# A change to a kernel

A Trainium2 kernel in Tile. Each change is traced through the code before it is run; then its result is given, and at the end why.

## The reference

~~~python
import jax, jax.numpy as jnp
from jax import lax
import numpy as np
D_MODEL = 1024
BATCH = 1
SEQ = 1024
DEPTH = 2
N_HEADS = 16
N_KV_HEADS = 2
HEAD_DIM = 64
GROUP = N_HEADS // N_KV_HEADS
ROT_DIM = HEAD_DIM // 4
ROPE_THETA = 500000.0
WINDOW = 128
BLOCK = 128
CONV_CH = D_MODEL // 2
CONV_WIDTH = 31
D_FF = -(-(8 * D_MODEL) // (3 * 256)) * 256
EPS = 1e-6
Q_W = N_HEADS * HEAD_DIM
KV_W = N_KV_HEADS * HEAD_DIM
IN_W = Q_W + 2 * KV_W + 2 * CONV_CH + 2 * D_MODEL
SPLITS = tuple(int(s) for s in np.cumsum([Q_W, KV_W, KV_W, CONV_CH, CONV_CH, D_MODEL])[:])
kernel_name = "hybrid_swa_sink_conformer_gated"
def rmsnorm(x, g):
    xf = x.astype(jnp.float32)
    y = xf * lax.rsqrt(jnp.mean(xf * xf, axis=-1, keepdims=True) + EPS)
    return (y * g.astype(jnp.float32)).astype(x.dtype)
def layernorm(x, g, b):
    xf = x.astype(jnp.float32)
    mu = jnp.mean(xf, axis=-1, keepdims=True)
    var = jnp.mean(jnp.square(xf - mu), axis=-1, keepdims=True)
    y = (xf - mu) * lax.rsqrt(var + EPS)
    return (y * g.astype(jnp.float32) + b.astype(jnp.float32)).astype(x.dtype)
def rope_tables(seq):
    inv_freq = ROPE_THETA ** (-jnp.arange(0, ROT_DIM, 2, dtype=jnp.float32) / ROT_DIM)
    ang = jnp.arange(seq, dtype=jnp.float32)[:, None] * inv_freq[None, :]
    return jnp.cos(ang), jnp.sin(ang)
def partial_rope(x, cos, sin):
    half = ROT_DIM // 2
    c = cos[None, :, None, :].astype(x.dtype)
    s = sin[None, :, None, :].astype(x.dtype)
    x1, x2, xp = x[..., :half], x[..., half:ROT_DIM], x[..., ROT_DIM:]
    return jnp.concatenate([x1 * c - x2 * s, x2 * c + x1 * s, xp], axis=-1)
def sliding_window_attention(q, k, v, sinks):
    B, T = q.shape[0], q.shape[1]
    nb = T // BLOCK
    qb = q.reshape(B, nb, BLOCK, N_KV_HEADS, GROUP, HEAD_DIM)
    def band(t):
        tp = jnp.pad(t, ((0, 0), (BLOCK, 0), (0, 0), (0, 0)))
        tp = tp.reshape(B, nb + 1, BLOCK, N_KV_HEADS, HEAD_DIM)
        return jnp.concatenate([tp[:, :-1], tp[:, 1:]], axis=2)
    kb, vb = band(k), band(v)
    scale = HEAD_DIM ** -0.5
    s = jnp.einsum('bnqkgd,bnskd->bnkgqs', qb, kb,
                   preferred_element_type=jnp.float32) * scale
    qi = jnp.arange(BLOCK)[:, None]
    sj = jnp.arange(2 * BLOCK)[None, :]
    rel = qi + BLOCK - sj
    kpos = jnp.arange(nb)[:, None, None] * BLOCK - BLOCK + sj
    mask = (rel >= 0) & (rel < WINDOW) & (kpos >= 0)
    s = jnp.where(mask[None, :, None, None], s, -jnp.inf)
    sink = sinks.astype(jnp.float32).reshape(N_KV_HEADS, GROUP)[None, None, :, :, None, None]
    m = jnp.maximum(jnp.max(s, axis=-1, keepdims=True), sink)
    p = jnp.exp(s - m)
    p = p / (jnp.sum(p, axis=-1, keepdims=True) + jnp.exp(sink - m))
    o = jnp.einsum('bnkgqs,bnskd->bnqkgd', p.astype(v.dtype), vb)
    return o.reshape(B, T, N_HEADS * HEAD_DIM)
def conformer_conv(u, ug, w_dw, b_dw, ln_g, ln_b, w_pw):
    a = u * jax.nn.sigmoid(ug)
    y = lax.conv_general_dilated(
        a, w_dw[:, None, :].astype(a.dtype), window_strides=(1,),
        padding=[(CONV_WIDTH - 1, 0)],
        dimension_numbers=('NWC', 'WIO', 'NWC'),
        feature_group_count=CONV_CH) + b_dw.astype(a.dtype)
    y = layernorm(y, ln_g, ln_b)
    y = jax.nn.silu(y)
    return jnp.einsum('btc,cd->btd', y, w_pw)
def setup_inputs(seed: int = 0) -> dict:
    key = jax.random.key(seed)
    ks = jax.random.split(key, 16)
    f32 = jnp.float32
    def nrm(k, shape, scale):
        return jax.random.normal(k, shape, f32) * scale
    return {
        "x": nrm(ks[0], (BATCH, SEQ, D_MODEL), 1.0),
        "norm_mix": 1.0 + nrm(ks[1], (DEPTH, D_MODEL), 0.02),
        "w_in": nrm(ks[2], (DEPTH, D_MODEL, IN_W), D_MODEL ** -0.5),
        "q_norm": 1.0 + nrm(ks[3], (DEPTH, HEAD_DIM), 0.02),
        "k_norm": 1.0 + nrm(ks[4], (DEPTH, HEAD_DIM), 0.02),
        "sinks": nrm(ks[5], (DEPTH, N_HEADS), 0.5),
        "conv_w": nrm(ks[6], (DEPTH, CONV_WIDTH, CONV_CH), CONV_WIDTH ** -0.5),
        "conv_b": nrm(ks[7], (DEPTH, CONV_CH), 0.02),
        "conv_ln_g": 1.0 + nrm(ks[8], (DEPTH, CONV_CH), 0.02),
        "conv_ln_b": nrm(ks[9], (DEPTH, CONV_CH), 0.02),
        "w_conv_out": nrm(ks[10], (DEPTH, CONV_CH, D_MODEL), CONV_CH ** -0.5),
        "w_out": nrm(ks[11], (DEPTH, D_MODEL, D_MODEL), D_MODEL ** -0.5),
        "norm_ffn": 1.0 + nrm(ks[12], (DEPTH, D_MODEL), 0.02),
        "w_gate_up": nrm(ks[13], (DEPTH, D_MODEL, 2 * D_FF), D_MODEL ** -0.5),
        "w_down": nrm(ks[14], (DEPTH, D_FF, D_MODEL), D_FF ** -0.5),
    }
def reference(x, norm_mix, w_in, q_norm, k_norm, sinks, conv_w, conv_b, conv_ln_g,
              conv_ln_b, w_conv_out, w_out, norm_ffn, w_gate_up, w_down):
    B, T = x.shape[0], x.shape[1]
    cos, sin = rope_tables(T)
    for l in range(DEPTH):
        h = rmsnorm(x, norm_mix[l])
        proj = jnp.einsum('btd,de->bte', h, w_in[l])
        q, k, v, u, ug, ga, gb = jnp.split(proj, SPLITS, axis=-1)
        q = q.reshape(B, T, N_HEADS, HEAD_DIM)
        k = k.reshape(B, T, N_KV_HEADS, HEAD_DIM)
        v = v.reshape(B, T, N_KV_HEADS, HEAD_DIM)
        q = partial_rope(rmsnorm(q, q_norm[l]), cos, sin)
        k = partial_rope(rmsnorm(k, k_norm[l]), cos, sin)
        a_out = sliding_window_attention(q, k, v, sinks[l])
        c_out = conformer_conv(u, ug, conv_w[l], conv_b[l], conv_ln_g[l],
                               conv_ln_b[l], w_conv_out[l])
        merged = jax.nn.sigmoid(ga) * a_out + jax.nn.sigmoid(gb) * c_out
        x = x + jnp.einsum('btd,de->bte', merged, w_out[l])
        h2 = rmsnorm(x, norm_ffn[l])
        gu = jnp.einsum('btd,df->btf', h2, w_gate_up[l])
        g, up = jnp.split(gu, 2, axis=-1)
        x = x + jnp.einsum('btf,fd->btd', jax.nn.silu(g) * up, w_down[l])
    return x
_drawn_inputs = setup_inputs
def setup_inputs(seed=0):
    import zlib
    import numpy as np
    out = dict(_drawn_inputs(seed))
    spreads = {}
    factors = {'norm_mix': 4.544,
     'q_norm': 8.0,
     'k_norm': 8.0,
     'sinks': 28.707,
     'conv_b': 3.132,
     'conv_ln_g': 5.149,
     'conv_ln_b': 5.727,
     'norm_ffn': 2.893}
    for name, (base, spread) in spreads.items():
        noise = np.random.default_rng([zlib.crc32(name.encode()), seed]).standard_normal(out[name].shape)
        drawn = base * np.exp(spread * noise) if base else spread * noise
        out[name] = __import__('jax').numpy.asarray(drawn.astype(out[name].dtype))
    for name, factor in factors.items():
        out[name] = (out[name] * factor).astype(out[name].dtype)
    return out
~~~

## The kernel

This version passes the check below. Parts that the changes do not touch are left out, as marked.

~~~python
import heapq
import itertools
from contextlib import ExitStack
import numpy as np
import concourse.bass as bass
import concourse.tile as tile
from concourse import mybir
from concourse.masks import make_identity
from concourse._compat import with_exitstack
F32 = mybir.dt.float32
F32R = mybir.dt.float32r
U32 = mybir.dt.uint32
AF = mybir.ActivationFunctionType
ALU = mybir.AluOpType
AX = mybir.AxisListType
PSUM = bass.MemoryType.PSUM
DRAM = bass.MemoryType.DRAM
P = 128
T = 1024
D = 1024
DEPTH = 2
KD = D // P
NB = T // P
HD = 64
NH = 16
CC = 4
CW = 31
DFF = 2816
NF = DFF // P
EPS = 1e-6
NEG = -1.0e30
HALF = 512
V_GM = 0
V_GF = 8
V_GQ = 16
V_GK = 20
V_CB = 21
V_LG = 25
V_LB = 29
V_CWT = 33
V_SK = V_CWT + CC * CW
V_IN = V_SK + NH
NV = V_IN + 4 * 8
W_Q, W_K, W_V, W_U, W_UG, W_GA, W_GB = 0, 8, 9, 10, 14, 18, 26
@with_exitstack
def trunk(ctx, tc, xT, win, wcv, wout, wgu, wdn, vecs, cosT, sinT, cosQ, sinQ, outT):
    nc = tc.nc
    def pool(name, bufs=1, space=None, stack=None, side=None):
        kw = dict(name=name, bufs=bufs, reuse_waits="tile")
        if side is not None:
            kw["side"] = side
        if space is not None:
            kw["space"] = space
        if space is DRAM:
            kw.pop("reuse_waits")
        return (stack or ctx).enter_context(tc.tile_pool(**kw))
# ... lines 57 to 62 left out
    ident = cst.tile([P, P], F32, name="ident")
    make_identity(nc, ident)
    onesD = cst.tile([P, 1], F32, name="onesD")
    nc.gpsimd.memset(onesD, 1.0 / D)
    onesC = cst.tile([P, 1], F32, name="onesC")
    nc.gpsimd.memset(onesC, 1.0 / HALF)
    onesmat = cst.tile([P, P], F32, name="onesmat")
    nc.gpsimd.memset(onesmat, 1.0)
    meanmat = cst.tile([P, P], F32, name="meanmat")
    nc.gpsimd.memset(meanmat, 1.0 / HALF)
    blk1 = cst.tile([P, 2], F32, name="blk1")
# ... lines 74 to 76 left out
    mprev = cst.tile([P, P], F32, name="mprev")
# ... lines 78 to 80 left out
    mneg = cst.tile([P, P], F32, name="mneg")
# ... lines 82 to 84 left out
    mhalf = cst.tile([P, 16], F32, name="mhalf")
    nc.gpsimd.memset(mhalf, -0.5)
    vec = []
    for l in range(DEPTH):
        v = cst.tile([P, NV], F32, name=f"vec{l}")
# ... lines 90 to 94 left out
    for l in range(DEPTH):
        for j in INPROJ:
            wseq.append((win[l, j], KD * P))
        for i in range(8):
# ... lines 99 to 104 left out
    def fetch(limit=len(wseq)):
        limit = min(limit, wends[part[0]])
        while given[2] < limit and given[2] <= given[0] + AHEAD + 1:
            src, n = wseq[given[2]]
            raw = wp.tile([P, n], F32, tag="raw", bufs=WRAW, name="raw")
# ... lines 110 to 112 left out
        while given[1] < given[2] and given[1] <= given[0] + AHEAD:
            n = wseq[given[1]][1]
            raw = raws.pop(0)
            wh = wp.tile([P, n], F32R, tag="wh", bufs=WHI, name="wh")
            wl = wp.tile([P, n], F32R, tag="wl", bufs=WLO, name="wl")
# ... lines 118 to 121 left out
    def next_w():
        fetch()
        given[0] += 1
        return ready.pop(0)
    fw = fq = actd = tdn = sdn = None
    pieces = []
    def piece(src, n=HALF, eng=None):
        hi = fw.tile([P, n], F32R, tag="phi", bufs=NPC, name="phi")
        nc.scalar.copy(hi, src)
        lo = fw.tile([P, n], F32R, tag="plo", bufs=NPC, name="plo")
        (eng or nc.gpsimd).tensor_tensor(out=lo, in0=src, in1=hi.bitcast(F32), op=ALU.subtract)
        return hi, lo
    def wraw(src, n=KD * P):
        r = fw.tile([P, n], F32, tag="fraw", bufs=NRAW, name="fraw")
        nc.sync.dma_start(r, src)
        return r
    def fsum():
        return fw.tile([P, HALF], F32, tag="fs", bufs=4, name="fs")
    def stream(l):
        c0, c1 = slice(0, HALF), slice(HALF, 2 * HALF)
        sub = lambda o, a, b, op=ALU.subtract: nc.vector.tensor_tensor(out=o, in0=a, in1=b, op=op)
        for i, f in enumerate(FORD):
            g, u = wraw(wgu[l, f]), wraw(wgu[l, NF + f])
            if i < NCL:
# ... lines 146 to 163 left out
        for _, (a, ac), (b, bc) in DOWN:
            for p in range(NG):
                r = fw.tile([P, D], F32, tag="fraw", bufs=NRAW, name="fraw")
# ... lines 167 to 170 left out
    def ahead(n):
        while len(pieces) < n:
            p = next(fstream, None)
            if p is None:
                return
            pieces.append(p)
    def next_p():
        ahead(PAHEAD)
        return pieces.pop(0)
# ... lines 180 to 182 left out
    def at(when, fn):
        heapq.heappush(events, (when, next(serial), fn))
    def after(n, fn):
        at(clock[0] + n, fn)
    busy = set()
    turn = [0]
    def when_free(bank, n, fn):
        def go():
            if bank in busy:
                after(0.25, go)
            else:
                fn()
        after(n, go)
    def tick():
        clock[0] += 1
        while events and events[0][0] <= clock[0]:
            heapq.heappop(events)[2]()
    def flush():
        while events:
            heapq.heappop(events)[2]()
    def mm3(ps, w, wc, x, first, last, ns=(0, 1)):
        wh, wl = w
        xh, xl = x
        for j, (a, b) in enumerate(((wh, xh), (wh, xl), (wl, xh))):
            for n in ns:
                sl = slice(n * HALF, (n + 1) * HALF)
                nc.tensor.matmul(ps[:, sl], a[:, wc], b[:, sl],
                                 start=first and j == 0, stop=last and j == 2)
    def pstile(wide=False):
        turn[0] = (turn[0] + 1) % 3 if wide else 0
        if wide and turn[0] == 2:
            return psm.tile([P, 4, 2 * P], F32, tag="S", bufs=1, name="ps").rearrange("p a b -> p (a b)")
        return psm.tile([P, T], F32, tag="ps", bufs=2, name="ps")
    def ps_pT(name):
        return psm.tile([P, HALF], F32, tag="pT", bufs=1, name=name)
    def ps_o(name):
        return psm.tile([P, HALF], F32, tag="po", bufs=1, name=name)
    def dense(xs, wide=False):
        w = next_w()
        ps = pstile(wide)
        n = len(xs)
        for k in range(n):
            mm3(ps, w, slice(k * P, (k + 1) * P), xs[k], k == 0, k == n - 1)
            if k < n - 1:
                tick()
        return ps
    def t4(name):
        return tp.tile([P, T], F32, tag="t4", bufs=T4, name=name)
    def pair(tag_i):
        h = hlp.tile([P, T], F32R, tag="hl", bufs=16, name=f"h{tag_i}")
        l_ = hlp.tile([P, T], F32R, tag="hl", bufs=16, name=f"l{tag_i}")
        return h, l_
    def split_plain(x, i):
        h, l_ = pair(i)
        nc.scalar.copy(h, x)
        nc.vector.tensor_tensor(out=l_, in0=x, in1=h.bitcast(F32), op=ALU.subtract)
        return h, l_
    def split_g(x, g, i):
        h, l_ = pair(i)
        nc.scalar.activation(h, x, AF.Copy, scale=g)
        nc.vector.scalar_tensor_tensor(out=l_, in0=x, scalar=g, in1=h.bitcast(F32),
                                       op0=ALU.mult, op1=ALU.subtract)
        return h, l_
    def sumsq(acc, x, e, first=False, add=None):
        sq = acc if e == 0 else t4("sq")
        if first:
            nc.gpsimd.tensor_tensor(out=sq, in0=x, in1=x, op=ALU.mult)
        else:
            nc.scalar.activation(sq, x, AF.Square)
        if e > 0:
            (add or nc.gpsimd).tensor_tensor(out=acc, in0=acc, in1=sq, op=ALU.add)
    def tokmean(pss, acc, ones):
        for b in range(NB):
            nc.tensor.matmul(pss[:, b:b + 1], acc[:, b * P:(b + 1) * P], ones, start=True, stop=True)
        return pss[:, 0:NB]
    def rsqrt_eps(pss, out):
        tmp = sm.tile([P, NB], F32, tag="rse", name="rse")
        nc.vector.tensor_scalar(out=tmp, in0=pss, scalar1=1.0, scalar2=EPS, op0=ALU.mult, op1=ALU.add)
        nc.gpsimd.tensor_tensor(out=out, in0=tmp, in1=mhalf[:, 0:NB], op=ALU.pow)
        return tmp
    def diag(r):
        dg = t4("dg")
        nc.vector.tensor_tensor(out=dg.rearrange("p (b c) -> p b c", b=NB),
                                in0=ident.unsqueeze(1).broadcast_to([P, NB, P]),
                                in1=r.unsqueeze(2).broadcast_to([P, NB, P]), op=ALU.mult)
        return dg
    def bcast_half(pb, dg, out, n):
        sl = slice(n * HALF, (n + 1) * HALF)
        nc.tensor.matmul(pb, onesmat, dg[:, sl], start=True, stop=True)
        nc.scalar.copy(out[:, sl], pb)
    xsp = None
    for l in range(DEPTH):
        vl = vec[l]
        def V(c, n=1):
            return vl[:, c:c + n]
# ... lines 278 to 280 left out
        if l == 0:
# ... lines 282 to 288 left out
            xin = [ip.tile([P, T], F32, name=f"xi{e}") for e in range(KD)]
# ... lines 290 to 303 left out
        e64 = mp.tile([P, NB], F32, name="e64")
        R = mp.tile([P, T], F32, name="R")
        lsum = mp.tile([P, T], F32, name="lsum")
        yd = [dp.tile([P, T], F32, name=f"yd{l}_{c}") for c in range(CC)]
        zd = [dp.tile([P, T], F32, name=f"zd{l}_{c}") for c in range(CC)]
        mA = [dp.tile([P, T], F32, name=f"mA{l}_{i}") for i in range(8)]
        sB = [dp.tile([P, T], F32, name=f"sB{l}_{i}") for i in range(8)]
        qr = [dp.tile([2, 2, 8, 8, T], F32, name=f"qr{l}_{g}") for g in range(2)]
        qn = [dp.tile([2, 3 * P, T], F32, name=f"qn{l}_{g}") for g in range(2)]
        att = ExitStack()
        ap_ = pool("ap", 1, None, att)
        def norm_a():
            rtok = sm.tile([P, NB], F32, tag="rtok", name="rtok")
            msx = rsqrt_eps(tokmean(ps_o("pss"), acc, onesD), rtok)
            nc.vector.tensor_scalar(out=e64, in0=msx, scalar1=HD * EPS, scalar2=None, op0=ALU.mult)
            dg = diag(rtok)
            [when_free('pT', 3 + 2 * n, lambda n=n: bcast_half(ps_pT("pb"), dg, R, n)) for n in range(2)]
        def inproj():
            return dense(xs)
        def tables(cos, sin):
            ts = [ap_.tile([P, T], F32, tag="A", bufs=AB, name=n) for n in ("ct", "st_")]
            nc.sync.dma_start(ts[0], cos)
            nc.sync.dma_start(ts[1], sin)
            return ts
        def rope(src, swaps, ts):
            rot = t4("rot")
            if len(swaps) > 2:
                nc.gpsimd.memset(rot, 0.0)
            for o, i, n in swaps:
                nc.sync.dma_start(rot[o:o + n], src[i:i + n])
            nc.gpsimd.tensor_tensor(out=src, in0=src, in1=ts[0], op=ALU.mult)
            nc.gpsimd.tensor_tensor(out=rot, in0=rot, in1=ts[1], op=ALU.mult)
            return rot
        def headnorm(sq, ones, n):
            pss = ps_o("pssh")
            for b in range(NB):
                nc.tensor.matmul(pss[:, n * b:n * b + n], sq[:, b * P:(b + 1) * P], ones,
                                 start=True, stop=True)
            return pss[:, 0:n * NB].rearrange("p (b h) -> p b h", h=n)
        def rope_add(src, rot):
            nc.vector.tensor_tensor(out=src, in0=src, in1=rot, op=ALU.add)
        kh = [ap_.tile([P, T], F32R, name=f"kh{h}") for h in range(2)]
        kl = [ap_.tile([P, T], F32R, name=f"kl{h}") for h in range(2)]
        vv = ap_.tile([P, NB, 2, P], F32R, name="vv")
        def keys(ps):
# ... lines 349 to 356 left out
            f8 = sm.tile([P, 16], F32, tag="f8", name="f8")
            def norm():
                fk = sm.tile([P, 16], F32, tag="fk", name="fk")
                ssb = sm.tile([P, NB, 2], F32, tag="ssb", name="ssb")
                nc.vector.tensor_tensor(out=ssb, in0=headnorm(sq, blk1, 2),
                                        in1=e64.unsqueeze(2).broadcast_to([P, NB, 2]), op=ALU.add)
                nc.gpsimd.tensor_tensor(out=fk, in0=ssb.rearrange("p b h -> p (b h)"), in1=mhalf, op=ALU.pow)
                nc.vector.tensor_scalar(out=f8, in0=fk, scalar1=8.0, scalar2=None, op0=ALU.mult)
# ... lines 365 to 378 left out
            def back(g, kdv, h):
                pk = ps_o("pk")
                for b in range(4):
                    nc.tensor.transpose(pk[:, b * P:(b + 1) * P], kdv[:, 2 * b + h, :], ident)
                sl = slice(g * HALF, (g + 1) * HALF)
                nc.scalar.copy(kh[h][:, sl], pk)
                nc.vector.tensor_tensor(out=kl[h][:, sl], in0=pk, in1=kh[h][:, sl].bitcast(F32),
                                        op=ALU.subtract)
# ... lines 387 to 390 left out
        def values(ps):
            v32 = t4("v32")
            nc.vector.tensor_tensor(out=v32, in0=ps, in1=R, op=ALU.mult)
            def turn(g):
                pt = ps_pT("ptv")
                for b in range(4):
                    bb = 4 * g + b
                    nc.tensor.transpose(pt[:, b * P:(b + 1) * P], v32[:, bb * P:(bb + 1) * P], ident)
                ptv = pt.rearrange("p (b h d) -> p b h d", b=4, h=2)
                vs = vv[:, 4 * g:4 * g + 4]
                for h in range(2):
                    nc.scalar.copy(vs[:, :, h, 0:HD], ptv[:, :, h, :])
                    nc.vector.tensor_tensor(out=vs[:, :, h, HD:P], in0=ptv[:, :, h, :],
                                            in1=vs[:, :, h, 0:HD].bitcast(F32), op=ALU.subtract)
            when_free('pT', 3, lambda: turn(0))
            when_free('pT', 6, lambda: turn(1))
        held_u = {}
        avals = {}
        def conv_u(c, ps):
            ur = t4("ur")
            nc.vector.tensor_tensor(out=ur, in0=ps, in1=R, op=ALU.mult)
            held_u[c] = ur
        def conv_g(c, ps):
            ug = t4("ug")
            nc.vector.tensor_tensor(out=ug, in0=ps, in1=R, op=ALU.mult)
            nc.scalar.activation(ug, ug, AF.Sigmoid)
            a = ap_.tile([P, T + CW - 1], F32, tag="a", bufs=2, name="a")
            nc.gpsimd.memset(a[:, 0:CW - 1], 0.0)
            nc.gpsimd.tensor_tensor(out=a[:, CW - 1:], in0=held_u.pop(c), in1=ug, op=ALU.mult)
            after(6, lambda: avals.update({c: a}))
        def conv_taps():
            for c in range(CC):
                while c not in avals:
                    yield 0
                a = avals.pop(c)
                w0 = V_CWT + c * CW
                y = ap_.tile([P, T], F32, tag="y", bufs=YB, name="y")
                nc.vector.tensor_scalar(out=y, in0=a[:, 0:T], scalar1=V(w0), scalar2=V(V_CB + c),
                                        op0=ALU.mult, op1=ALU.add)
                yield 1
                for j in range(1, CW):
                    nc.vector.scalar_tensor_tensor(out=y, in0=a[:, j:j + T], scalar=V(w0 + j),
                                                   in1=y, op0=ALU.mult, op1=ALU.add)
                    if j == CW - 1:
                        if c == 0:
                            nc.scalar.copy(lsum, y)
                        else:
                            nc.gpsimd.tensor_tensor(out=lsum, in0=lsum, in1=y, op=ALU.add)
                        nc.sync.dma_start(yd[c], y)
                    yield 1
            while True:
                yield 0
        taps = conv_taps()
        conv_done = [0]
        def tap(when):
            if next(taps):
                conv_done[0] += 1
                when += TS
            else:
                when += 0.5
            if conv_done[0] < CC * CW:
                at(when, lambda: tap(when))
            else:
                when_free('pT', LN1, ln_mean)
        def ln_mean():
            ys = {}
            def load(c):
                ys[c] = ap_.tile([P, T], F32, tag="a", bufs=2, name="y")
                nc.sync.dma_start(ys[c], yd[c])
            def mean(n):
                sl = slice(n * HALF, (n + 1) * HALF)
                pb = ps_pT("pmu")
                nc.tensor.matmul(pb, meanmat, lsum[:, sl], start=True, stop=True)
                nc.scalar.copy(lsum[:, sl], pb)
            def center(c):
                y = ys[c]
                nc.vector.tensor_tensor(out=y, in0=y, in1=lsum, op=ALU.subtract)
                sq = s2 if c == 0 else t4("sq")
                nc.scalar.activation(sq, y, AF.Square)
                nc.sync.dma_start(yd[c], y)
                if c > 0:
                    after(2, lambda: nc.vector.tensor_tensor(out=s2, in0=s2, in1=sq, op=ALU.add))
                if c < 2:
                    load(c + 2)
            def var():
                rln = sm.tile([P, NB], F32, tag="rln", name="rln")
                rsqrt_eps(tokmean(ps_o("pssl"), s2, onesC), rln)
                load(0)
                load(1)
                def spread():
                    dg = diag(rln)
                    for n in range(2):
                        when_free('pT', 1.5 + 2 * n, lambda n=n: bcast_half(ps_pT("pb"), dg, lsum, n))
                after(4, spread)
                for c in range(CC):
                    after(10 + LC[c], lambda c=c: out(c))
            def out(c):
                y = ys[c]
                nc.vector.tensor_tensor(out=y, in0=y, in1=lsum, op=ALU.mult)
                nc.scalar.activation(y, y, AF.Silu, bias=V(V_LB + c), scale=V(V_LG + c))
                nc.sync.dma_start(zd[c], y)
                if c < 2:
                    load(c + 2)
            s2 = ap_.tile([P, T], F32, tag="y", bufs=YB, name="s2")
            load(0)
            load(1)
            mean(0)
            when_free('pT', 2, lambda: mean(1))
            for c in range(CC):
                after(4 + LC[c], lambda c=c: center(c))
            when_free('po', 4 + LC[3] + 6, var)
        qready = {}
        ssq = {}
        qtab = []
        units_done = [0]
        def queries(t, ps):
            g, m = t // 4, t % 4
            gain = V(V_GQ + m)
            if t == 0:
                qtab.extend(tables(cosQ, sinQ))
            sq = t4("sqh")
            def store(*x):
                for w in range(2):
                    dst = qn[g][w, (m - 1) * P:m * P] if m else qr[g][w].rearrange("s h r t -> (s h r) t")
                    nc.sync.dma_start(dst, x[w])
            if m:
                hi, lo = (ap_.tile([P, T], F32R, tag=f"q{w}", bufs=1, name=f"q{w}") for w in "hl")
                nc.scalar.activation(hi, ps, AF.Copy, scale=gain)
                nc.scalar.activation(sq, ps, AF.Square)
                def rest():
                    nc.vector.scalar_tensor_tensor(out=lo, in0=ps, scalar=gain, in1=hi.bitcast(F32),
                                                   op0=ALU.mult, op1=ALU.subtract)
                    store(hi.bitcast(F32), lo.bitcast(F32))
                after(QL, rest)
            else:
                q32 = t4("q32")
                nc.scalar.activation(q32, ps, AF.Copy, scale=gain)
                nc.scalar.activation(sq, ps, AF.Square)
                rot = rope(q32, [(0, HD, HD), (HD, 0, HD)], qtab)
                def split():
                    rope_add(q32, rot)
                    hi = t4("q0h")
                    nc.scalar.copy(hi.bitcast(F32R), q32)
                    after(1.5, lambda: low(hi))
                def low(hi):
                    nc.vector.tensor_tensor(out=q32.bitcast(F32R), in0=q32, in1=hi, op=ALU.subtract)
                    store(hi, q32)
                after(QSP, split)
            def norm():
                pss = headnorm(sq, V(V_IN + 8 * m, 8), 8)
                if m == 0:
                    ssq[g] = sm.tile([P, NB, 8], F32, tag="ssq", bufs=2, name="ssq")
                    base = e64.unsqueeze(2).broadcast_to([P, NB, 8])
                else:
                    base = ssq[g]
                busy.add('po')
                def add():
                    nc.vector.tensor_tensor(out=ssq[g], in0=pss, in1=base, op=ALU.add)
                    busy.remove('po')
                    for i in ((), (0,), (1,), (2, 3))[m]:
                        factors(g, i)
                after(QN2, add)
            when_free('po', QN, norm)
        def factors(g, p):
            i = 4 * g + p
            if units_done[0] < 4 * (i - 1):
                after(1, lambda: factors(g, p))
                return
            fq = sm.tile([P, 16], F32, tag="fq", bufs=3, name="fq")
            nfq = sm.tile([P, 16], F32, tag="nfq", bufs=3, name="nfq")
            sr = sm.tile([P, NB, 2], F32, tag="sr", bufs=3, name="sr")
            own = ssq[g][:, :, 2 * p:2 * p + 2]
            fv = fq.rearrange("p (b h) -> p b h", h=2)
            nc.gpsimd.tensor_tensor(out=fv, in0=own, in1=mhalf.rearrange("p (b h) -> p b h", h=2), op=ALU.pow)
            qs = [ap_.tile([P, T], F32R, tag="qs", bufs=QSB, name=f"qs{h}") for h in range(2)]
            for h in range(2):
                hh = 2 * p + h
                for w in range(2):
                    q = qs[h].bitcast(F32)
                    nc.sync.dma_start(q[w * HD:w * HD + 16], qr[g][w, :, hh])
                    nc.sync.dma_start(q[w * HD + 16:(w + 1) * HD], qn[g][w, hh * 48:(hh + 1) * 48])
            def finish():
                nc.vector.tensor_scalar(out=nfq, in0=fq, scalar1=-1.0, scalar2=None, op0=ALU.mult)
                nc.vector.tensor_tensor(out=sr, in0=own, in1=fv, op=ALU.mult)
                nc.vector.tensor_tensor(
                    out=sr, in0=sr,
                    in1=V(V_SK + 2 * i, 2).unsqueeze(1).broadcast_to([P, NB, 2]), op=ALU.mult)
            after(4, finish)
            at(clock[0] + 5, lambda: qready.update({i: (fq, nfq, sr, qs)}))
        def units():
            n = units_done[0]
            if n // 4 not in qready:
                after(0.5, units)
                return
            unit_s(n // 4, n % 4)
            units_done[0] += 1
            if n < 31:
                after(SP, units)
        Av = {}
        def unit_s(i, j):
            fq, nfq, sr, qs = qready[i]
            hk = i // 4
            if j == 0:
                Av[i] = ap_.tile([P, T], F32, tag="A", bufs=AB, name="A")
            S = psm.tile([P, 4, 2 * P], F32, tag="S", bufs=1, name="S")
            for n in range(4):
                b, h = 2 * j + n // 2, n % 2
                qb = qs[h][:, b * P:(b + 1) * P]
                c0 = P if b == 0 else 0
                ks = slice(b * P - P + c0, (b + 1) * P)
                nc.tensor.matmul(S[:, n, c0:], qb, kh[hk][:, ks], start=True, stop=False)
                nc.tensor.matmul(S[:, n, c0:], qb, kl[hk][:, ks], start=False, stop=True)
            sc = ap_.tile([P, 4, P + 1], F32, tag="sc", bufs=SCB, name="sc")
            nc.gpsimd.tensor_copy(sc[:, :, P], sr[:, 2 * j:2 * j + 2].rearrange("p b h -> p (b h)"))
            f0 = 2 if j == 0 else 0
            nc.scalar.copy(sc[:, f0:, 0:P], S[:, f0:, P:])
            den = sm.tile([P, 4], F32, tag="den", bufs=3, name="den")
            def top():
                if j == 0:
                    nc.vector.tensor_tensor(out=sc[:, 0:2, 0:P], in0=S[:, 0:2, P:],
                                            in1=mneg.unsqueeze(1).broadcast_to([P, 2, P]), op=ALU.add)
                nc.vector.copy_predicated(
                    sc[:, f0:, 0:P], mprev.bitcast(U32).unsqueeze(1).broadcast_to([P, 4 - f0, P]),
                    S[:, f0:, 0:P])
                mx = sm.tile([P, 4], F32, tag="mx", name="mx")
                nc.vector.tensor_reduce(out=mx, in_=sc, axis=AX.X, op=ALU.max)
                nm = sm.tile([P, 4], F32, tag="nm", name="nm")
                nc.vector.tensor_tensor(out=nm, in0=mx, in1=nfq[:, 4 * j:4 * j + 4], op=ALU.mult)
                for n in range(4):
                    nc.scalar.activation(sc[:, n], sc[:, n], AF.Exp, bias=nm[:, n:n + 1],
                                         scale=fq[:, 4 * j + n:4 * j + n + 1], accum_out=den[:, n:n + 1])
            def norm():
                ri = sm.tile([P, 4], F32, tag="ri", name="ri")
                nc.vector.reciprocal(ri, den)
                for n in range(4):
                    nc.scalar.activation(sc[:, n, 0:P], sc[:, n, 0:P], AF.Copy, scale=ri[:, n:n + 1])
            after(T1, top)
            after(T2, norm)
            when_free('pT', TD, lambda: unit_t(i, j, sc))
        def unit_t(i, j, sc):
            busy.add('pT')
            pt = ps_pT("pT").rearrange("p (n q) -> p n q", n=4)
            for n in range(4):
                nc.tensor.transpose(pt[:, n], sc[:, n, 0:P], ident)
            ph = ap_.tile([P, 4, P], F32R, tag="ph", bufs=1, name="ph")
            nc.scalar.copy(ph, pt)
            pl = ap_.tile([P, 4, P], F32R, tag="pl", bufs=1, name="pl")
            after(0.6, lambda: masks(i, j, pt, ph, pl))
        def masks(i, j, pt, ph, pl):
            nc.vector.tensor_tensor(out=pl, in0=pt, in1=ph.bitcast(F32), op=ALU.subtract)
            busy.remove('pT')
            own = []
            for k, src in enumerate((ph, pl)):
                mo = ap_.tile([P, 4, P], F32R, tag=f"mo{k}", bufs=1, name="mo")
                nc.gpsimd.affine_select(out=mo, in_=src.bitcast(F32), pattern=[[0, 4], [1, P]],
                                        compare_op=ALU.is_ge, fill=0.0, base=0, channel_multiplier=-1)
                own.append(mo)
                nc.gpsimd.affine_select(out=src, in_=src.bitcast(F32), pattern=[[0, 4], [-1, P]],
                                        compare_op=ALU.is_gt, fill=0.0, base=0, channel_multiplier=1)
            when_free('po', AD - 0.6, lambda: unit_o(i, j, own, (ph, pl)))
        def unit_o(i, j, own, prv):
            hk = i // 4
            A = Av[i]
            busy.add('po')
            po = ps_o("po")
            for bi in range(2):
                b = 2 * j + bi
                terms = [(b, own[0]), (b, own[1])]
                if b > 0:
                    terms += [(b - 1, prv[0]), (b - 1, prv[1])]
                for n, (kb, pm) in enumerate(terms):
                    nc.tensor.matmul(po[:, bi * 2 * P:(bi + 1) * 2 * P], vv[:, kb, hk, :],
                                     pm[:, 2 * bi:2 * bi + 2].rearrange("p n q -> p (n q)"),
                                     start=n == 0, stop=n == len(terms) - 1)
            pov = po.rearrange("p (b h q) -> p b h q", b=2, h=2)
            sh = sm.tile([P, 2, P], F32, tag="sh", bufs=1, name="sh")
            nc.scalar.copy(sh[0:HD], pov[HD:P, :, 0, :])
            nc.scalar.copy(sh[HD:P], pov[0:HD, :, 1, :])
            av = A[:, 2 * j * P:(2 * j + 2) * P].rearrange("p (b q) -> p b q", b=2)
            def add():
                for h in range(2):
                    hs = slice(h * HD, (h + 1) * HD)
                    nc.vector.tensor_tensor(out=av[hs], in0=pov[hs, :, h, :], in1=sh[hs], op=ALU.add)
                busy.remove('po')
                done_o.add((i, j))
            after(1.2, add)
        gheld = {}
        def gate(ps):
            g = t4("g")
            nc.vector.tensor_tensor(out=g, in0=ps, in1=R, op=ALU.mult)
            nc.scalar.activation(g, g, AF.Sigmoid)
            return g
        done_o = set()
        def mul_a(i):
            if (i, 3) not in done_o:
                after(1, lambda: mul_a(i))
                return
            g = gheld.pop(i)
            nc.gpsimd.tensor_tensor(out=g, in0=g, in1=Av.pop(i), op=ALU.mult)
            nc.sync.dma_start(mA[i], g)
        wk, wv = next_w(), next_w()
        psk = pstile()
        psv = psm.tile([P, 4, 2 * P], F32, tag="S", bufs=1, name="psv").rearrange("p a b -> p (a b)")
        both = ((wk, psk), (wv, psv))
        steps = [(k, (0, 1), both) for k in range(KD)]
        if l > 0:
            steps = [(k, (0, 1), both) for k in range(4, KD)] + [(k, (0,), both) for k in range(4)]
            steps += [(k, (1,), (x,)) for x in both for k in range(4)]
        for i, (k, ns, wps) in enumerate(steps):
            for w, ps in wps:
                mm3(ps, w, slice(k * P, (k + 1) * P), xs[k], i == 0, k == steps[-1][0], ns)
            if i < 7:
                tick()
        after(0 if l else NA, norm_a)
        dve = ExitStack()
        dve.enter_context(tc.manual_schedule(engines={mybir.EngineType.DVE}))
        keys(psk)
        tick()
        def project(j):
            ps = inproj()
            if j < W_K:
                queries(j, ps)
            elif W_U <= j < W_UG:
                conv_u(j - W_U, ps)
            elif W_UG <= j < W_GA:
                conv_g(j - W_UG, ps)
            elif W_GA <= j < W_GB:
                gheld[j - W_GA] = gate(ps)
                mul_a(j - W_GA)
            else:
                nc.sync.dma_start(sB[j - W_GB], gate(ps))
        for idx, j in enumerate(INPROJ[2:-TAIL]):
            if idx == 0:
                after(NV_, lambda: values(psv))
            project(j)
            if idx == 1:
                tap(clock[0] + 2)
            if j == W_Q + 1:
                after(S0, units)
            tick()
        while events:
            tick()
        assert conv_done[0] == CC * CW
        dve.close()
        att.close()
        zp_s = ExitStack()
        zp = pool("zp", 1, None, zp_s)
        zs = []
        for c in range(CC):
            z = zp.tile([P, T], F32, tag="z", bufs=4, name="z")
            nc.sync.dma_start(z, zd[c])
            zh = zp.tile([P, T], F32R, name=f"zh{c}")
            nc.scalar.copy(zh, z)
            zl = zp.tile([P, T], F32R, name=f"zl{c}")
            nc.vector.tensor_tensor(out=zl, in0=z, in1=zh.bitcast(F32), op=ALU.subtract)
            zs.append((zh, zl))
        for j in INPROJ[-TAIL:]:
            project(j)
            tick()
        ms = []
        for i in range(8):
            ga = zp.tile([P, T], F32, tag="ga", bufs=3, name="ga")
            nc.sync.dma_start(ga, mA[i])
            gb = zp.tile([P, T], F32, tag="gb", bufs=3, name="gb")
            nc.sync.dma_start(gb, sB[i])
            ps = dense(zs, True)
            nc.vector.tensor_tensor(out=gb, in0=ps, in1=gb, op=ALU.mult)
            nc.vector.tensor_tensor(out=gb, in0=gb, in1=ga, op=ALU.add)
            ms.append(split_plain(gb, f"m{i}"))
        zp_s.close()
        mix.close()
        lft = ExitStack()
        fw = pool("fw", 1, None, lft)
        fstream = stream(l)
        xst = ExitStack()
        xp = pool("xp", 1, None, xst)
        xacc = [xp.tile([P, T], F32, name=f"xa{e}") for e in range(KD)]
        xsp = [dp.tile([P, T], F32, name=f"xs{l}_{e}") for e in range(KD)]
        actd = [dp.tile([P, T], F32, name=f"act{l}_{f}") for f in range(NF)]
        tdn = [dp.tile([P, T], F32, name=f"td{l}_{f}") for f in range(NF)]
        sdn = [dp.tile([P, D], F32, name=f"sd{l}_{f}") for f in range(NF)]
        for e in range(KD):
            nc.sync.dma_start(xacc[e], xT[e] if l == 0 else xnx[e])
            ps = dense(ms, True)
            if e >= KD - 3:
                ahead(2 * (e - KD + 4))
            nc.vector.tensor_tensor(out=xacc[e], in0=xacc[e], in1=ps, op=ALU.add)
            nc.sync.dma_start(xsp[e], xacc[e])
            tick()
        rgt.close()
        psx.close()
        rgt = ExitStack()
        psf = ExitStack()
        fps = pool("fps", 1, PSUM, psf)
        def bank(name="b"):
            return fps.tile([P, HALF], F32, tag="b", bufs=8, name=name)
        def prod(ps, a, ai, bh, bl, first, last):
            ah, al = a
            for j, (w, x) in enumerate(((ah, bh), (ah, bl), (al, bh))):
                nc.tensor.matmul(ps, w[:, ai * P:(ai + 1) * P], x, start=first and j == 0,
                                 stop=last and j == 2, skip_group_check=True)
        def prod4(ps, a, b, first, last):
            for k in range(4):
                prod(ps, a, k, b[0][:, k], b[1][:, k], first and k == 0, last and k == 3)
        bp = pool("bp", 1, None, rgt, "right")
        B = {}
        for n in ("11", "21", "22"):
            B[n] = [bp.tile([P, 4, HALF], F32R, name=f"B{n}{w}") for w in "hl"]
        acc = t4("acc")
        b12 = ExitStack()
        b12p = pool("b12", 1, None, b12, "right")
        B["12"] = [b12p.tile([P, 4, HALF], F32R, name=f"B12{w}") for w in "hl"]
        for e in range(KD):
            x, g = xacc[e], V(V_GF + e)
            for n in range(2):
# ... lines 806 to 815 left out
        R = fp.tile([P, T], F32, name="R")
        def fnorm():
            rtok = sm.tile([P, NB], F32, tag="rtok", name="rtok")
            rsqrt_eps(tokmean(bank("pss"), acc, onesD), rtok)
            dg = diag(rtok)
            for n in range(2):
                after(4 + 2 * n, lambda n=n: bcast_half(bank("pb"), dg, R, n))
# ... lines 823 to 844 left out
        def subs(*ops):
            for o, x, y in ops:
                nc.vector.tensor_tensor(out=o, in0=x, in1=y, op=ALU.subtract)
# ... lines 848 to 857 left out
            def late():
                subs((b[:, h1], b[:, h1], a[:, h0]), (b[:, h0], b[:, h1], b[:, h0]))
                nc.sync.dma_start(tdn[f - NG], a)
                nc.sync.dma_start(tdn[f], b)
            after(3, lambda: subs((a[:, h0], a[:, h1], a[:, h0]), (a[:, h1], b[:, h1], a[:, h1])))
            after(4, late)
        def block_sums(p, when):
            lo, up = (fq.tile([P, D], F32, tag=f"dw{k}", bufs=1, name="dw") for k in range(2))
            nc.sync.dma_start(lo, wdn[l, p])
            nc.sync.dma_start(up, wdn[l, p + NG])
            def last():
                subs((up[:, h0], up[:, h0], lo[:, h0]))
                nc.sync.dma_start(sdn[p], lo)
                nc.sync.dma_start(sdn[p + NG], up)
            after(when[0], lambda: nc.vector.tensor_tensor(out=up[:, h1], in0=lo[:, h1], in1=up[:, h1], op=ALU.add))
            after(when[1], lambda: subs((lo[:, h1], lo[:, h0], lo[:, h1])))
            after(when[2], lambda: subs((lo[:, h0], up[:, h1], lo[:, h0])))
            after(when[3], last)
        h0, h1 = slice(0, HALF), slice(HALF, T)
        for n in ("t1", "t2", "t3", "t4"):
            B[n] = [btp.tile([P, 4, HALF], F32R, name=f"B{n}{w}") for w in "hl"]
        for f in FORD[:NCL]:
# ... lines 880 to 883 left out
            for m in range(2):
                bs = [bank(), bank()]
                held.append(bs)
                for kk in range(2):
                    a = next_p()
                    for k in range(4):
                        for n in range(2):
                            bb = B[f"{1 + kk}{1 + n}"]
                            prod(bs[n], a, k, bb[0][:, k], bb[1][:, k], kk == 0 and k == 0, kk == 1 and k == 3)
                        tick()
            gu = [t4("g"), t4("u")]
            for m, bs in enumerate(held):
                for n, sl in enumerate((h0, h1)):
                    nc.vector.tensor_tensor(out=gu[m][:, sl], in0=bs[n], in1=R[:, sl], op=ALU.mult)
            finish(f, *gu)
        b12.close()
        fq = pool("fq", 1, None, fst)
        def half(name):
            return fq.tile([P, HALF], F32, tag="c", bufs=4, name=name)
        dve = ExitStack()
        dve.enter_context(tc.manual_schedule(engines={mybir.EngineType.DVE}))
        add = lambda o, x, y, op=ALU.add: nc.vector.tensor_tensor(out=o, in0=x, in1=y, op=op)
        for i, f in enumerate(FORD):
            if i < NCL:
                continue
# ... lines 909 to 954 left out
        if not last:
            wp = pool("w", 1, None, rgt, "right")
            hlp = pool("hl", 1, None, rgt, "right")
            xnx = [dp.tile([P, T], F32, name=f"xn{e}") for e in range(KD)]
# ... lines 959 to 962 left out
        us = [da.tile([P, HALF], F32, name=f"us{e}") for e in range(4)]
        u3 = [da.tile([P, HALF], F32, name=f"u3{e}") for e in range(4)]
        begun = set()
        def half_of(e, n):
            x = da.tile([P, HALF], F32, tag="x", bufs=6, name="x")
            nc.sync.dma_start(x, xsp[e][:, hv[n]])
            return x
        def done(e, n, x):
            if last:
                nc.sync.dma_start(outT[e][:, hv[n]], x)
                return
            nc.sync.dma_start(xnx[e][:, hv[n]], x)
            g = vec[l + 1][:, V_GM + e:V_GM + e + 1]
            h, l_ = (t[:, hv[n]] for t in xs[e])
            nc.scalar.activation(h, x, AF.Copy, scale=g)
            nc.vector.scalar_tensor_tensor(out=l_, in0=x, scalar=g, in1=h.bitcast(F32),
                                           op0=ALU.mult, op1=ALU.subtract)
            if n not in begun:
                begun.add(n)
                nc.scalar.activation(acc[:, hv[n]], x, AF.Square)
            else:
                nc.scalar.activation(x, x, AF.Square)
                nc.vector.tensor_tensor(out=acc[:, hv[n]], in0=acc[:, hv[n]], in1=x, op=ALU.add)
        def evict(name, e, b):
            add = lambda o, x, y, op=ALU.add: nc.vector.tensor_tensor(out=o, in0=x, in1=y, op=op)
            if name == "p1":
                nc.scalar.copy(us[e], b)
            elif name == "p6":
                add(us[e], b, us[e])
            elif name == "p7":
                add(u3[e], b, us[e])
            elif name == "p2":
                x = left[e]
                add(x, x, b)
                done(e, 0, x)
            elif name == "p5":
                x = left[e]
                add(x, x, u3[e])
                add(x, x, b)
                done(e + 4, 1, x)
            elif name == "p4":
                x = left[e]
                add(x, x, b, ALU.subtract)
                done(e + 4, 0, x)
            else:
                x = left[e]
                add(x, x, b)
                done(e, 1, x)
        left = {}
        for n, (name, _, _) in enumerate(DOWN):
            bs = bk[4 * (n % 2):4 * (n % 2) + 4]
            go, end = name not in ("p2", "p3"), name not in ("p1", "p5")
            fl = FL if name == "p3" else 1
            for p in range(NG - fl):
                w, a = next_p(), next_p()
                for e in range(4):
                    prod(bs[e], w, e, a[0], a[1], go and p == 0, False)
                if 1 <= p < 5 and name in HALVES:
                    up, n = HALVES[name]
                    left[p - 1] = half_of(p - 1 + up, n)
                if 4 <= p < 8 and name in ("p3", "p4"):
                    x, u = left[p - 4], us[p - 4] if name == "p3" else u3[p - 4]
                    nc.vector.tensor_tensor(out=x, in0=x, in1=u, op=ALU.add)
            wa = [(next_p(), next_p()) for _ in range(fl)]
            for e in range(4):
                for i, (w, a) in enumerate(wa):
                    prod(bs[e], w, e, a[0], a[1], False, end and i == fl - 1)
                evict(name, e, bs[e])
                tick()
        dst.close()
        lft.close()
        psf.close()
NG = NF // 2
FORD = [f for p in range(NG) for f in (p, p + NG)]
DOWN = [("p1", (0, (0, 0)), (0, (0, 0))), ("p6", (1, (0, 0)), (1, (1, 1))), ("p2", (0, (1, 0)), (0, (1, 0))),
        ("p7", (1, (0, 1)), (1, (0, 1))), ("p5", (1, (1, 1)), (1, (0, 0))), ("p4", (0, (1, 1)), (1, (1, 0))),
        ("p3", (1, (1, 0)), (0, (1, 1)))]
HALVES = {"p2": (0, 0), "p5": (4, 1), "p4": (4, 0), "p3": (0, 1)}
NCL = 2
NPC = 7
PAHEAD = 5
NRAW = 4
FL = 3
_u = [W_U + c for c in range(CC)]
_ug = [W_UG + c for c in range(CC)]
_ga = [W_GA + i for i in range(8)]
_gb = [W_GB + i for i in range(8)]
INPROJ = [W_K, W_V, _u[0], _ug[0], 0, 4, 1, _u[1], _ug[1], 2, _gb[0], 3, _u[2], _ug[2], _ga[0], 5, _ga[1],
          _u[3], _ug[3], 6, _ga[2], 7, _gb[1], _ga[3], _gb[2], _ga[4], _gb[3], _gb[4], _ga[5], _gb[5],
          _ga[6], _ga[7], _gb[6], _gb[7]]
_E = mybir.EngineType
MAN = {_E.PE}
AB = 2
AHEAD = 1
TD, AD = 9, 5.5
S0 = 14
YB = 2
QL, QN2 = 1.5, 1.5
SP = 5.6
TAIL = 2
T1, T2, SCB = 2.2, 4.5, 2
QSP = 7
TS = 1.42
LN1 = 7
LC = (0, 2, 7, 9)
NA = 2
NV_ = 7
FN = 6
QN = 5
QSB = 4
WRAW, WHI, WLO, T4 = 2, 3, 2, 4
def _tables():
    inv = (500000.0 ** (-np.arange(0, 16, 2) / 16)).astype(np.float32)
    ang = np.arange(T, dtype=np.float32)[:, None] * inv[None, :]
    c = np.cos(ang.astype(np.float64)).astype(np.float32).T
    s = np.sin(ang.astype(np.float64)).astype(np.float32).T
    ct = np.ones((P, T), np.float32)
    st = np.zeros((P, T), np.float32)
    for o in (0, HD):
        ct[o:o + 8] = c
        ct[o + 8:o + 16] = c
        st[o:o + 8] = -s
        st[o + 8:o + 16] = s
    cq, sq = np.tile(c, (16, 1)), np.tile(s, (16, 1))
    sq[:HD] *= -1
    return ct, st, cq, sq
def _query_rows():
    r = np.arange(NH * HD).reshape(2, 8, HD)
    out = []
    for g in range(2):
        out.append(r[g][:, :16].reshape(8, 2, 8).transpose(1, 0, 2).ravel())
        out.append(r[g][:, 16:].ravel())
    return np.concatenate(out)
def _tiles(w, k, n):
    L = w.shape[0]
    return np.ascontiguousarray(
        w.reshape(L, k, P, n, P).transpose(0, 3, 2, 1, 4).reshape(L, n, P, k * P))
def _layout(i):
    i = {k: np.asarray(v) for k, v in i.items()}
    vecs = np.zeros((DEPTH, P, NV), np.float32)
    rows = _query_rows()
    for l in range(DEPTH):
        v = vecs[l]
        v[:, V_GM:V_GM + 8] = i["norm_mix"][l].reshape(8, P).T
        v[:, V_GF:V_GF + 8] = i["norm_ffn"][l].reshape(8, P).T
        for m in range(4):
            v[:, V_GQ + m] = i["q_norm"][l][rows[m * P:(m + 1) * P] % HD]
            v[:, V_IN + 8 * m:V_IN + 8 * m + 8] = rows[m * P:(m + 1) * P, None] // HD == np.arange(8)
        v[:, V_GK] = np.tile(i["k_norm"][l], 2)
        v[:, V_CB:V_CB + CC] = i["conv_b"][l].reshape(CC, P).T
        v[:, V_LG:V_LG + CC] = i["conv_ln_g"][l].reshape(CC, P).T
        v[:, V_LB:V_LB + CC] = i["conv_ln_b"][l].reshape(CC, P).T
        v[:, V_CWT:V_CWT + CC * CW] = i["conv_w"][l].reshape(CW, CC, P).transpose(2, 1, 0).reshape(P, CC * CW)
        v[:, V_SK:V_SK + NH] = np.broadcast_to(i["sinks"][l][None, :], (P, NH))
    ct, st, cq, sq = _tables()
    win = i["w_in"].copy()
    win[:, :, :NH * HD] = win[:, :, rows]
    return dict(
        xT=np.ascontiguousarray(i["x"][0].T).reshape(KD, P, T),
        win=_tiles(win, KD, 34),
        wcv=_tiles(i["w_conv_out"], CC, 8),
        wout=_tiles(i["w_out"], KD, 8),
        wgu=_tiles(i["w_gate_up"], KD, 2 * NF),
        wdn=np.ascontiguousarray(i["w_down"]).reshape(DEPTH, NF, P, D),
        vecs=vecs, cosT=ct, sinT=st, cosQ=cq, sinQ=sq,
    )
def kernel(**inputs):
# ... lines 1130 to 1134 left out
    for name, a in arrays.items():
        args[name] = nc.dram_tensor(name, a.shape, F32, kind="ExternalInput").ap()
    args["outT"] = nc.dram_tensor("outT", (KD, P, T), F32, kind="ExternalOutput").ap()
# ... lines 1138 to 1142 left out
~~~

## The check

Each version is built for the chip and then run in the instruction-level simulator with its race detector on. The run must end, and the outputs must be finite and agree with the reference within bounds. A version can fail by a data race, a semaphore race, a deadlock, NaN or inf, wrong values, a read of memory that it has not written, or a refusal by the build. The simulator fills memory that was never written with NaN and refuses most reads of bytes that still belong to an earlier tile. Tile gives a tile its slot at its first write; tiles of one tag take their slots in the order in which the code first writes them, while other ready work may be reordered; a deadlock over slots is found when the kernel is built.

## Change 1, to the kernel above

~~~diff
--- before.py
+++ after.py
@@ -503,10 +503,11 @@
         ssq = {}
         qtab = []
         units_done = [0]
+        normed = [set(), set()]
         def queries(t, ps):
             g, m = t // 4, t % 4
             gain = V(V_GQ + m)
-            if t == 0:
+            if m == 0 and not qtab:
                 qtab.extend(tables(cosQ, sinQ))
             sq = t4("sqh")
             def store(*x):
@@ -538,7 +539,7 @@
                 after(QSP, split)
             def norm():
                 pss = headnorm(sq, V(V_IN + 8 * m, 8), 8)
-                if m == 0:
+                if g not in ssq:
                     ssq[g] = sm.tile([P, NB, 8], F32, tag="ssq", bufs=2, name="ssq")
                     base = e64.unsqueeze(2).broadcast_to([P, NB, 8])
                 else:
@@ -547,8 +548,10 @@
                 def add():
                     nc.vector.tensor_tensor(out=ssq[g], in0=pss, in1=base, op=ALU.add)
                     busy.remove('po')
-                    for i in ((), (0,), (1,), (2, 3))[m]:
-                        factors(g, i)
+                    normed[g].add(m)
+                    for i, need in enumerate(({0, 1}, {0, 1, 2}, {0, 2, 3}, {0, 3})):
+                        if m in need and need <= normed[g]:
+                            factors(g, i)
                 after(QN2, add)
             when_free('po', QN, norm)
         def factors(g, p):
@@ -723,9 +726,9 @@
             if idx == 0:
                 after(NV_, lambda: values(psv))
             project(j)
-            if idx == 1:
+            if j == W_UG:
                 tap(clock[0] + 2)
-            if j == W_Q + 1:
+            if {W_Q, W_Q + 1} <= set(INPROJ[2:idx + 3]) and j in (W_Q, W_Q + 1):
                 after(S0, units)
             tick()
         while events:
@@ -1047,9 +1050,9 @@
 _ug = [W_UG + c for c in range(CC)]
 _ga = [W_GA + i for i in range(8)]
 _gb = [W_GB + i for i in range(8)]
-INPROJ = [W_K, W_V, _u[0], _ug[0], 0, 4, 1, _u[1], _ug[1], 2, _gb[0], 3, _u[2], _ug[2], _ga[0], 5, _ga[1],
-          _u[3], _ug[3], 6, _ga[2], 7, _gb[1], _ga[3], _gb[2], _ga[4], _gb[3], _gb[4], _ga[5], _gb[5],
-          _ga[6], _ga[7], _gb[6], _gb[7]]
+INPROJ = [W_K, W_V, 1, _u[0], 0, _ug[0], 4, 2, _u[1], 3, _ug[1], _ga[0], _u[2], 5, _ug[2], _ga[1], 6, _gb[0], _ga[2],
+          7, _ga[3], _u[3], _ug[3], _ga[4], _gb[1], _gb[2], _ga[5], _gb[3], _gb[4], _ga[6], _gb[5], _ga[7],
+          _gb[6], _gb[7]]
 _E = mybir.EngineType
 MAN = {_E.PE}
 AB = 2
~~~

### Trace

1. The diff, in order.
 - `normed = [set(), set()]`: new Python bookkeeping per query group, no memory.
 - `if m == 0 and not qtab:` replaces `if t == 0:`; guards the `tables` tiles (tag "A", 2 slots).
 - `if g not in ssq:` replaces `if m == 0:`; decides which norm creates `ssq[g]` (tag "ssq", 2 slots) and takes `e64` as base.
 - The call of `factors` now depends on `need` sets, not on `m` alone; it touches `qs` tiles and the DRAM tiles `qr[g]`, `qn[g]`.
 - `tap` starts at `j == W_UG`; `units` starts when both 0 and 1 have been projected.
 - `INPROJ` reordered: weight order, PSUM use, `t4` order.

2. Is the new `INPROJ` still a permutation? Counting: K, V, 1, u0, 0, ug0, 4, 2, u1, 3 (10); ug1, ga0, u2, 5, ug2, ga1, 6, gb0, ga2, 7 (20); ga3, u3, ug3, ga4, gb1, gb2, ga5, gb3, gb4, ga6 (30); gb5, ga7, gb6, gb7 (34). Queries 0 to 7, four u, four ug, eight ga and eight gb each appear once. `wseq` is built from the same list, so weights match tiles, and the last `TAIL = 2` remain gb6 and gb7. This closes.

3. Do the `need` sets name the right row blocks? Head hh reads `qn[g][w, hh * 48:(hh + 1) * 48]`, and block m writes rows (m-1)*128 to m*128. Heads 0 and 1 take rows 0-95: block 1. Heads 2 and 3 take 96-191: blocks 1 and 2. Heads 4 and 5 take 192-287: blocks 2 and 3. Heads 6 and 7 take 288-383: block 3. All take `qr`, written by m = 0. The sets {0,1}, {0,1,2}, {0,2,3}, {0,3} agree. Each m is added once, so each pair fires once, at its last member.

4. Is the sum seeded once when block 1 comes first? Its norm finds `g not in ssq`, makes the tile and takes `e64` as base. `busy.add('po')` holds until `add` has run, so the norm of block 0 comes later and takes `base = ssq[g]`. Group 1 runs 4, 5, 6, 7. The sum is sound.

5. `qtab`: t = 0 is still before t = 4, so the first m = 0 query creates the tables, and the second finds the list filled. Tag "A": the tables are last read by the rope of t = 4, 16 ticks after t = 0, while the first write of `Av[0]` comes in `unit_o`'s `add`, roughly 30 ticks after t = 0. No inversion shows there.

6. `tap` starts at idx 3 (ug0), where `conv_g` puts `avals[0]` in after 6 ticks; `conv_taps` yields 0 until then. The `units` condition: at idx 0 the slice `INPROJ[2:3]` is {1}, false; at idx 2 it is {1, u0, 0} and j = 0, true. It fires once, since j = 1 has passed.

7. The remaining question: what does block 0 being the last member of {0, 1} do to the time at which `factors(0, 0)` is emitted? In the earlier order, block 0 came two projections before block 1. Each projection is 7 ticks in `dense` plus one after `project`, so 8. The pair was then released 16 ticks after block 0, plus the norm's delay. Now block 0 itself releases it.

8. Let X be the clock when `queries(0, ps)` runs. The path of the data: `after(QSP, split)` with `QSP = 7` sets `split` at X+7. `split` does `rope_add`, the `hi` copy, and `after(1.5, lambda: low(hi))`, which is due at X+8.5 and, since the clock moves by whole ticks, runs at X+9. Only `low` calls `store(hi, q32)`, and only `store` writes `qr[0]`: `dst = ... qr[g][w].rearrange(...)`.

9. The path of the norm: `when_free('po', QN, norm)` with `QN = 5` tries at X+5. With the bank free, `headnorm` is emitted and `after(QN2, add)` with 1.5 makes `add` due at X+6.5, run at X+7. In that same tick the heap holds `add` at X+6.5 and `split` at X+7; `add` pops first. It does `normed[0].add(0)`, giving {0, 1}, and p = 0 has `m in need and need <= normed[g]`, so `factors(0, 0)` is called at once.

10. Does `factors` hold itself back? `i = 0`, and the test is `units_done[0] < 4 * (i - 1)`, which is 0 < -4: false. So it goes on in the same call and emits `nc.sync.dma_start(q[w * HD:w * HD + 16], qr[g][w, :, hh])` for hh = 0, 1 and w = 0, 1. These reads of `qr[0]` are traced at X+7; the only writes of `qr[0]` are traced at X+9.

11. Could `po` be busy long enough to push the read behind the store? The norm would have to be delayed by at least about two ticks. Block 1's norm held it from 5 to 7 ticks after its own query, and that query was at X-16, so it was clear by X-9. `units` starts no earlier than X+14, so no `unit_o` is open. The layer-norm `var` comes after all taps. Part of `keys` is left out, but what is printed of it (`back`, `norm`) sets no `busy`, and `keys` ran about 24 ticks before. Nothing printed holds `po` at X+5.

12. Does the dependency tracker repair this? It derives order from traced accesses: a read traced before a write is a write-after-read, so the store would wait for the load, not the reverse. `qr = [dp.tile(...)]` is a fresh tile per layer and group, with no earlier write. So the loads for heads 0 and 1 take bytes that nobody wrote. The `qn` rows are fine: block 1's `rest` stored them 1.5 ticks after its query.

13. Other pairs: p = 1 is released by block 2, 24 ticks after block 0, well behind the store at X+9; group 1's pairs are released by 5, 6 and 7, each later than t = 4's store. Only heads 0 and 1 of group 0 are struck, in each layer.

14. Weighing: the read in `factors(0, 0)` precedes the first write of `qr[0]` by two ticks of emission, on every schedule, since program order fixes it. If the load were let through, NaN would spread through `S`, but the read of unwritten DRAM comes first. No race is expected, because the tracker does order the two, only in the wrong direction. The forecast is a read of never-written memory.

Verdict before the run: it reads memory that it has not written, or goes out of bounds (chance of passing: 5 in 100).

### Result

The version produced NaN or inf.

~~~text
NonfiniteError: qr0_0_228 has 16384 nan elements, 100%
~~~

## Trying a fix

Steps 8 to 10 found it: `qr0_0_228` is `qr[0]` of layer 0, and 16384 is one `qr[g][w, :, hh]` load, 2 x 8 x 1024, traced before `store`. `factors` must wait for block 0's store; gating there leaves the norm's timing alone.

~~~diff
--- before.py
+++ after.py
@@ -505,4 +505,5 @@
         units_done = [0]
         normed = [set(), set()]
+        stored = set()
         def queries(t, ps):
             g, m = t // 4, t % 4
@@ -512,4 +513,5 @@
             sq = t4("sqh")
             def store(*x):
+                stored.add(t)
                 for w in range(2):
                     dst = qn[g][w, (m - 1) * P:m * P] if m else qr[g][w].rearrange("s h r t -> (s h r) t")
@@ -557,5 +559,5 @@
         def factors(g, p):
             i = 4 * g + p
-            if units_done[0] < 4 * (i - 1):
+            if units_done[0] < 4 * (i - 1) or 4 * g not in stored:
                 after(1, lambda: factors(g, p))
                 return
~~~

With X the clock of query tile 0, `factors(0, 0)` retries at X+8 and X+9; `low`, due at X+8.5, pops before the second retry, so the loads follow the store. Blocks 1 to 3 store 2 ticks after their query, before any norm's `add`. `qready` moves to X+14, and `units`, queued earlier for X+14, retries at X+15. That shift reorders manual DVE work against `t4` and tag "A" slots, a small risk; no tile is added. Chance of passing: 86 in 100.

The patched version passed the check.

The run confirms that waiting for block 0's store removes the NaN and that the later start of the units breaks nothing; the patched version was not run on a chip. It cures the fault and keeps the new order. The gate binds for `factors(0, 0)` alone: its loads come two ticks later and the first unit one.

## Why change 1 failed

The deciding rule is Tile's: it orders accesses as traced, so a load traced before the only store of its bytes has nothing to wait for. The passing kernel was protected by its order 0, 4, 1: block 0 released no pair, and block 1's `add` came at X+23, behind the store at X+9. A chip would load stale DRAM as 16 rows per half of heads 0 and 1, so it is harmed too (not run).

The trace in hindsight. The forecast had the failure and its cause right, but the class in the verdict, a read of unwritten memory, was not the one reported, NaN or inf. Steps 8 to 10 decided it, and they hold. Step 14's "the read of unwritten DRAM comes first" holds for the event, while the checker announced it as NaN in the DRAM tile that the load reads. The result supports step 11, which rested partly on the left-out lines of `keys`: `po` did not delay the norm past the store. The patched version bears this out, since the wait for block 0's store was all that it added.

To carry over. When a reorder lets another block be the last to release a consumer, compare the scheduled tick of every producer's store with the release, not only the statistic that triggers it; Tile cannot order a load behind a store traced after it.
